# A change to a kernel

A Trainium2 kernel in raw Bass for eight cores. Each change is traced through the code before it is run; then its result is given, and at the end why.

## The inputs

From the reference program:

~~~python
D_MODEL = 1024
BATCH = 8
SEQ = 2048
DEPTH = 1
CTX_LEN = 256
GRID_W = 64
H_A = 8
DN_A = 64
DR_A = 32
DV_A = 64
W_A = H_A * DV_A
Q_LORA = 256
KV_LORA = 128
ROPE_FREQS = DR_A // 4
ROPE_BASE = 10000.0
Q_BLOCK = 128
H_B = 4
DH_B = 128
W_B = H_B * DH_B
QKV_BS = 4
N_QKV_BLK = W_B // QKV_BS
CONV_W = 3
CHUNK = 64
W_MIX = W_A + W_B
N_IN = Q_LORA + KV_LORA + DR_A + W_A + 3 * W_B
SPLITS = (Q_LORA,
          Q_LORA + KV_LORA,
          Q_LORA + KV_LORA + DR_A,
          Q_LORA + KV_LORA + DR_A + W_A,
          Q_LORA + KV_LORA + DR_A + W_A + W_B,
          Q_LORA + KV_LORA + DR_A + W_A + 2 * W_B)
ALPHA = (2.0 * DEPTH) ** 0.25
BETA = (8.0 * DEPTH) ** -0.25
LN_EPS = 1e-5
RMS_EPS = 1e-6
def setup_inputs(seed: int = 0) -> dict:
    key = jax.random.key(seed)
    ks = jax.random.split(key, 32)
    L = DEPTH
    f32 = jnp.float32
    def nrm(k, shape, s):
        return jax.random.normal(k, shape, f32) * s
    f_bias = jnp.linspace(3.0, 6.0, H_B, dtype=f32)
    b_gate = jnp.concatenate([nrm(ks[20], (L, H_B), 0.1),
                              f_bias + nrm(ks[21], (L, H_B), 0.1),
                              nrm(ks[22], (L, H_B), 0.1),
                              f_bias + nrm(ks[23], (L, H_B), 0.1)], axis=-1)
    return {
        "x": nrm(ks[0], (BATCH, SEQ, D_MODEL), 1.0),
        "c": nrm(ks[1], (BATCH, D_MODEL), 1.0),
        "ctx": nrm(ks[2], (BATCH, CTX_LEN, D_MODEL), 1.0),
        "c_ctx": nrm(ks[3], (D_MODEL,), 1.0),
        "ln_in_g": 1.0 + nrm(ks[4], (D_MODEL,), 0.02),
        "ln_in_b": nrm(ks[5], (D_MODEL,), 0.02),
        "w_ada": nrm(ks[6], (L, D_MODEL, 3 * D_MODEL), 0.5 * D_MODEL ** -0.5),
        "b_ada": nrm(ks[7], (L, 3 * D_MODEL), 0.02),
        "w_in": nrm(ks[8], (L, D_MODEL, N_IN), D_MODEL ** -0.5),
        "g_qa": 1.0 + nrm(ks[9], (L, Q_LORA), 0.02),
        "w_qb": nrm(ks[10], (L, Q_LORA, H_A * (DN_A + DR_A)), Q_LORA ** -0.5),
        "g_kva": 1.0 + nrm(ks[11], (L, KV_LORA), 0.02),
        "w_kvb": nrm(ks[12], (L, KV_LORA, H_A * (DN_A + DV_A)), KV_LORA ** -0.5),
        "conv_w": nrm(ks[13], (L, CONV_W, W_B), CONV_W ** -0.5),
        "conv_b": nrm(ks[14], (L, W_B), 0.02),
        "w_mq": nrm(ks[15], (L, N_QKV_BLK, QKV_BS, QKV_BS), QKV_BS ** -0.5),
        "w_mk": nrm(ks[16], (L, N_QKV_BLK, QKV_BS, QKV_BS), QKV_BS ** -0.5),
        "w_mv": nrm(ks[17], (L, N_QKV_BLK, QKV_BS, QKV_BS), QKV_BS ** -0.5),
        "w_gate": nrm(ks[18], (L, 3 * W_B, 4 * H_B), (3 * W_B) ** -0.5),
        "b_gate": b_gate,
        "mh_g": 1.0 + nrm(ks[24], (L, W_B), 0.02),
        "skip": 1.0 + nrm(ks[25], (L, W_B), 0.02),
        "w_out": nrm(ks[26], (L, W_MIX, D_MODEL), BETA * W_MIX ** -0.5),
        "ln_g": 1.0 + nrm(ks[27], (L, D_MODEL), 0.02),
        "ln_b": nrm(ks[28], (L, D_MODEL), 0.02),
    }
~~~

## The kernel

This version passes the check below. Parts that the changes do not touch are left out, as marked.

~~~python
import numpy as np
from contextlib import ExitStack
import concourse.bass as bass
import concourse.mybir as mybir
from concourse.bass_utils import run_bass_kernel_spmd
F32 = mybir.dt.float32
BF16 = mybir.dt.bfloat16
AF = mybir.ActivationFunctionType
ALU = mybir.AluOpType
D = 1024
T_LAT = 2048
T_CTX = 256
T_ALL = T_LAT + T_CTX
NT = T_ALL // 128
LN_EPS = 1e-5
RMS_EPS = 1e-6
ALPHA = 2.0 ** 0.25
ATT_SCALE = 96.0 ** -0.5
NV = 115
V_GIN, V_BIN, V_BADA, V_CW, V_CB, V_MHG, V_SKIP, V_GQA, V_GKVA, V_WM = 0, 8, 16, 40, 52, 56, 60, 64, 66, 67
C_QA, C_KVA, C_KR, C_ZA, C_XM, C_OM, C_ZM = 0, 256, 384, 416, 928, 1440, 1952
BLOCKS = [(0, 256)] + [(256 + 512 * j, 512) for j in range(4)]
class Eng:
    def __init__(self, e):
        self.e = e
        self.seen = {}
    def wait_ge(self, sem, val):
        if val > self.seen.get(sem.name, 0):
            self.e.wait_ge(sem, val)
            self.seen[sem.name] = val
# ... lines 31 to 37 left out
def build_nc():
# ... lines 39 to 41 left out
        return nc.dram_tensor(name, list(shape), dt, kind="ExternalOutput" if out else "ExternalInput").ap()
# ... lines 43 to 45 left out
    vecs_d = dram("vecs", [128, NV])
# ... lines 47 to 58 left out
    def sbx(stack, name, shape, dt=F32):
        return stack.enter_context(nc.sbuf_tensor(name, list(shape), dt))
    def sb(name, shape, dt=F32):
        return sbx(es, name, shape, dt)
    def sem(name):
        return es.enter_context(nc.semaphore(name))
# ... lines 65 to 69 left out
    ones_b = sb("ones_b", [128, 128], BF16)
    vecs = sb("vecs_sb", [128, NV])
# ... lines 72 to 80 left out
    qnT = sb("qnT", [128, 2, T_LAT], BF16)
    kvnT = sb("kvnT", [128, T_ALL], BF16)
    Kh = [sb("Kh%d" % i, [128, T_ALL], BF16) for i in range(2)]
# ... lines 84 to 86 left out
    rope2 = sb("rope2", [128, T_LAT])
    sm = ExitStack()
    Ktm = sbx(sm, "Ktm", [128, NT, 4, 128], BF16)
    Vtm = sbx(sm, "Vtm", [128, NT, 4, 130], BF16)
    gts = sbx(sm, "gts", [128, NT, 16])
    wqk = sbx(sm, "wqk", [128, 4, 128], BF16)
    WBa = sbx(sm, "WBa", [128, 8, 512], BF16)
# ... lines 94 to 104 left out
    wsm = [vecs[:, V_WM + 16 * i:V_WM + 16 * i + 16].rearrange("p (h o) -> p h o", o=4) for i in range(3)]
    BD = sbx(sm2, "BD", [128, 32, 4])
    dcw = sbx(sm2, "dcw", [128, 3, 4, 128], BF16)
    wxm = rope2[:].bitcast(BF16).rearrange("p (k n) -> p k n", n=512)
    xt = [qnT[:, 0, :].bitcast(F32), qnT[:, 1, :].bitcast(F32),
          extra[:, 0:4, :].rearrange("p a b -> p (a b)").bitcast(F32),
          extra[:, 4:8, :].rearrange("p a b -> p (a b)").bitcast(F32),
          Kh[0][:, 0:2 * D].bitcast(F32), Kh[1][:, 0:2 * D].bitcast(F32)]
    xn = [xn2[0], xn2[1], kvnT[:, 0:D], kvnT[:, D:2 * D]]
# ... lines 114 to 116 left out
    wadag = [qnT[:].rearrange("p a (b n) -> p (a b) n", n=1024), extra[:].rearrange("p (a b) n -> p a (b n)", b=2)]
# ... lines 118 to 120 left out
    def ntile(j):
        return BLOCKS[j][1] // 128
# ... lines 123 to 138 left out
    for kind, j, f in groups:
# ... lines 140 to 142 left out
    d_vecs, d_cc, d_bgb, d_wg, d_wxm = sem("d_vecs"), sem("d_cc"), sem("d_bgb"), sem("d_wg"), [sem("d_wxm%d" % i) for i in range(2)]
    d_wada = [sem("d_wada%d" % i) for i in range(6)]
    d_xt = [sem("d_xt%d" % i) for i in range(6)]
    d_wba = sem("d_wba")
    p_const, p_set, p_bd = sem("p_const"), sem("p_set"), sem("p_bd")
    a_scc, v_ada, v_AB = sem("a_scc"), sem("v_ada"), sem("v_AB")
    v_ln, a_rs, v_xn = sem("v_ln"), sem("a_rs"), sem("v_xn")
    t_tr, a_uT, v_uT = sem("t_tr"), sem("a_uT"), sem("v_uT")
    v_wbd, v_dcw = sem("v_wbd"), sem("v_dcw")
    t_ring, a_ring, v_ring = sem("t_ring"), sem("a_ring"), sem("v_ring")
    def xcols(j):
        t0, N = BLOCKS[j]
        return t0, N, xcol(t0)
    with nc.Block() as block:
        @block.sync
        def _(eng):
# ... lines 159 to 165 left out
            eng.dma_start(out=vecs[:], in_=vecs_d).then_inc(d_vecs, 16)
# ... lines 167 to 174 left out
        def _(eng):
# ... lines 176 to 178 left out
            eng.memset(ones_b[:], 1.0).then_inc(p_const, 1)
# ... lines 180 to 330 left out
        def _(eng):
# ... lines 332 to 334 left out
            def rstd(i0, i1, done):
                e.wait_ge(v_ln, 6 * i1)
                st = stats[:, 2 * i0:2 * i1, 1]
                eng.activation(out=st, in_=st, func=AF.Ln, bias=LN_EPS).then_inc(a_rs, 1)
                e.wait_ge(a_rs, done + 1)
                eng.activation(out=st, in_=st, func=AF.Exp, scale=-0.5).then_inc(a_rs, 1)
            def gather(i):
                for hh in range(2):
                    e.wait_ge(t_tr, 2 * i + 1 + hh)
                    m = eng.activation(out=uT[:, 4 * hh:4 * hh + 4, i * 256:(i + 1) * 256], in_=ps_t[i % 2][hh], func=AF.Copy)
                m.then_inc(a_uT, 1)
            def v_tokens(j):
                t0, N, c0 = xcols(j)
                for f in range(0, ntile(j), 2):
                    g = gno["v", j, f]
                    e.wait_ge(t_ring, g + 1)
                    eng.activation(out=Vtm[:, t0 // 128 + f, :, 0:128], in_=RING[g % 4].rearrange("p (h n) -> p h n", n=128),
                                   func=AF.Copy).then_inc(a_ring, 1)
            def k_tokens(j):
                t0, N, c0 = xcols(j)
                for f in range(0, ntile(j), 2):
                    g = gno["k", j, f]
                    e.wait_ge(t_ring, g + 1)
                    eng.activation(out=Ktm[:, t0 // 128 + f, :, :].rearrange("p h n -> p (h n)"), in_=RING[g % 4].bitcast(BF16)[:, 0:512], func=AF.Copy).then_inc(a_ring, 1)
# ... lines 359 to 363 left out
            for j in range(7):
# ... lines 365 to 369 left out
                if j < 5:
                    t0, N, c0 = xcols(j)
                    for f in (0, 2):
                        g = gno["x", j, f]
                        e.wait_ge(t_ring, g + 1)
                        eng.activation(out=xmT[:, f, c0:c0 + N], in_=RING[g % 4][:, 0:N], func=AF.Copy).then_inc(a_ring, 1)
                if 1 <= j < 6:
                    t0, N, c0 = xcols(j - 1)
                    e.wait_ge(d_vecs, 16)
                    for f in range(4):
                        g = gno["c", j - 1, f]
                        e.wait_ge(t_ring, g + 1)
                        eng.activation(out=xcT[:, f, t0:t0 + N], in_=RING[g % 4][:, 0:N], func=AF.Silu,
                                       bias=vecs[:, V_CB + f:V_CB + f + 1]).then_inc(a_ring, 1)
# ... lines 384 to 387 left out
        def _(eng):
# ... lines 389 to 398 left out
            def normalise(i):
                e.wait_ge(a_rs, 2 * i + 2 if i < 3 else 8 + 2 * ((i - 3) // 2))
                e.wait_ge(t_tr, 2 * (i - 2) + 2)
                for t in range(2):
                    ti = 2 * i + t
                    eng.tensor_scalar(out=xn[ti % 4], in0=xt[ti % 6], scalar1=stats[:, ti, 0:1], scalar2=stats[:, ti, 1:2],
                                      op0=ALU.subtract, op1=ALU.mult).then_inc(v_xn, 1)
            def modulate(j):
                jj = 1 if j == 0 else 0
                t0, N = BLOCKS[j]
                e.wait_ge(a_uT, halves(j)[-1] + 1)
                for c in range(8):
                    m = eng.tensor_scalar(out=uT[:, c, t0:t0 + N], in0=uT[:, c, t0:t0 + N],
                                          scalar1=AB[:, jj, 0, c:c + 1], scalar2=AB[:, jj, 1, c:c + 1],
                                          op0=ALU.mult, op1=ALU.add)
# ... lines 414 to 422 left out
            for i in range(3):
                for h in range(4):
                    eng.tensor_tensor(out=wbd[i][:, h, :].rearrange("p (g o) -> p g o", o=4), in0=BD[:],
                                      in1=wsm[i][:, h, :].unsqueeze(1).to_broadcast([128, 32, 4]),
                                      op=ALU.mult).then_inc(v_wbd, 1)
            normalise(0)
            normalise(1)
# ... lines 430 to 433 left out
            normalise(2)
            e.wait_ge(p_const, 3)
            for j in range(3):
                for f in range(4):
                    eng.tensor_scalar(out=dcw[:, j, f, :], in0=ident_f[:],
                                      scalar1=vecs[:, V_CW + j * 4 + f:V_CW + j * 4 + f + 1], scalar2=None,
                                      op0=ALU.mult).then_inc(v_dcw, 1)
# ... lines 441 to 443 left out
            eng.tensor_scalar(out=wqk[:].rearrange("p h n -> p (h n)"), in0=bk, scalar1=128.0 ** -0.5, scalar2=None,
                              op0=ALU.mult).then_inc(v_ring, 1)
            bk = done("ada", 0, 0)
            av = ada[:, 0:16, :]
            bias = vecs[:, V_BADA:V_BADA + 16].unsqueeze(2).to_broadcast([128, 16, 2])
            for c in range(4):
                e.wait_ge(v_ada, c)
                m = eng.tensor_tensor(out=av, in0=bk[:, c * 32:c * 32 + 32].rearrange("p (n b) -> p n b", b=2),
                                      in1=bias if c == 0 else av, op=ALU.add)
                m.then_inc(v_ada if c < 3 else v_ring, 1)
            e.wait_ge(v_ring, 6)
            eng.tensor_scalar(out=t1[:], in0=ada[:, 8:16, :].rearrange("p c b -> p b c"), scalar1=1.0, scalar2=None,
                              op0=ALU.add).then_inc(v_AB, 1)
            e.wait_ge(v_AB, 1)
            for a, vv in ((0, V_GIN), (1, V_BIN)):
                eng.tensor_tensor(out=AB[:, :, a, :], in0=t1[:], in1=vecs[:, vv:vv + 8].unsqueeze(1).to_broadcast([128, 2, 8]),
                                  op=ALU.mult).then_inc(v_AB, 1)
            e.wait_ge(v_AB, 3)
            eng.tensor_tensor(out=AB[:, :, 1, :], in0=AB[:, :, 1, :], in1=ada[:, 0:8, :].rearrange("p c b -> p b c"),
                              op=ALU.add).then_inc(v_AB, 1)
# ... lines 464 to 467 left out
            for j in range(7):
# ... lines 469 to 473 left out
                for f in (1, 3):
# ... lines 475 to 478 left out
                    if j < 3:
                        normalise(2 * j + 3 + f // 2)
# ... lines 481 to 485 left out
                if j == 6:
                    bk = done("gate", 0, 0)
                    eng.tensor_tensor(out=ada[:, 16:24, :], in0=bk[:, 0:16].rearrange("p (n b) -> p n b", b=2),
                                      in1=vecs[:, V_BADA + 16:V_BADA + 24].unsqueeze(2).to_broadcast([128, 8, 2]),
                                      op=ALU.add).then_inc(v_ring, 1)
                if j >= 2:
                    t0, N, c0 = xcols(j - 2)
                    bk = done("g", j - 2, 0)
                    eng.tensor_tensor(out=gts[:, t0 // 128:(t0 + N) // 128, :],
                                      in0=bk[:, 0:N // 8].rearrange("p (t n) -> p t n", n=16),
                                      in1=bgb[:].unsqueeze(1).to_broadcast([128, N // 128, 16]), op=ALU.add).then_inc(v_ring, 1)
                    for f in range(1, ntile(j - 2), 2):
                        bk = done("k", j - 2, f)
                        eng.tensor_copy(out=Ktm[:, t0 // 128 + f, :, :].rearrange("p h n -> p (h n)"), in_=bk.bitcast(BF16)[:, 0:512]).then_inc(v_ring, 1)
    sm2.close()
    WBb = sbx(sm, "WBb", [128, 8, 512], BF16)
    lft = sbx(sm, "lft", [128, NT, 2, 4])
    lf = sbx(sm, "lf", [128, 2, NT, 4])
    bend = sbx(sm, "bend", [128, 2, NT, 4])
    gt = sbx(sm, "gt", [128, 2, NT, 4])
    wt = sbx(sm, "wt", [128, 2, NT, 4])
    Et = sbx(sm, "Et", [128, 2, NT, 4])
    Vw = [sbx(sm, "Vw%d" % i, [128, 4, 130], BF16) for i in range(2)]
    qf = [sbx(sm, "qf%d" % i, [128, 4, 128], BF16) for i in range(2)]
    S0m = [sbx(sm, "S0m%d" % i, [128, 4, 128], BF16) for i in range(2)]
# ... lines 511 to 519 stand in the diff
    gts5 = gts[:].rearrange("p t (d a b) -> p d a t b", d=2, a=2)
    rope = extra[:].rearrange("p a b -> p (a b)").bitcast(F32)
    SWAP = ((0, 8), (8, 0), (16, 24), (24, 16))
    bX, bY = bank_of[0], bank_of[1]
    PB = [bank_of[2], bank_of[3]]
    pnum = pair[2][:].rearrange("p (h n) -> p h n", n=256)
    pupd = pair[3][:].rearrange("p (h n) -> p h n", n=256)
    chunks = [(1, ti) for ti in [1, 0] + list(range(NT - 1, 1, -1))] + [(0, ti) for ti in range(NT)]
    NC = len(chunks)
# ... lines 529 to 537 stand in the diff
    cost = {"stk": 1, "stq": 2}
    costs = [cost.get(kind, 4 if b == 0 else 8) for kind, b, f in projs]
    pfree, np_ = [], {"a": 0, "v": 0}
    for kind, b, f in projs:
        w = "v" if kind == "kr" else "a"
        np_[w] += 1
        pfree.append((w, np_[w]))
    pno = {k: g for g, k in enumerate(projs)}
    def plan():
        yield "tables", 0
        todo = list(range(len(projs)))
        for _ in range(3):
            yield "proj", todo.pop(0)
        yield "state", 0
        for n in range(NC):
# ... lines 553 to 559 left out
            for _ in range((k + 1) // 2):
                yield "proj", todo.pop(0)
            if n + 1 < NC:
                yield "state", n + 1
            for _ in range(k // 2):
                yield "proj", todo.pop(0)
        while todo:
            yield "proj", todo.pop(0)
    def lat_cols(b):
        return uT[:, :, BLOCKS[b][0]:BLOCKS[b][0] + 512]
    OM = {1: extra[:, 0:4, :], 2: extra[:, 4:8, :], 3: lat_cols(1)[:, 4:8, :], 4: lat_cols(2)[:, 0:4, :]}
    ZM = {2: lat_cols(1)[:, 0:4, :], 3: lat_cols(2)[:, 4:8, :], 4: lat_cols(3)[:, 0:4, :]}
    def zm_at(b, cc):
        if b == 1:
            return uT[:, cc // 2:8:2, (cc % 2) * 128:(cc % 2) * 128 + 128]
        return ZM[b][:, :, cc * 128:cc * 128 + 128]
    d_rope = [sem("d_rope%d" % a) for a in range(2)]
    d_watt = sem("d_watt")
    d_wom, d_wzm = sem("d_wom"), sem("d_wzm")
    d_wq, d_wkv = [sem("d_wq%d" % i) for i in range(4)], sem("d_wkv")
    d_rope2, d_kr = [sem("d_ropeb%d" % i) for i in range(4)], sem("d_kr")
# ... lines 581 to 590 stand in the diff
        return 3 * b + 1 if b > 0 else 0
    with nc.Block() as block:
        @block.sync
        def _(eng):
            for a in range(2):
                eng.dma_start(out=rope[64 + 32 * a:96 + 32 * a, :], in_=rope_d[a]).then_inc(d_rope[a], 16)
            e = Eng(eng)
            e.wait_ge(v_nrm, n_q(4))
            for i in range(4):
                eng.dma_start(out=rope2[32 * i:32 * i + 32, :], in_=rope_d[i % 2]).then_inc(d_rope2[i], 16)
            e.wait_ge(v_rope, 8)
            for i, lo in ((0, 96), (1, 64), (1, 96)):
                eng.dma_start(out=Kh[i][lo:lo + 32, :], in_=Kh[0][64:96, :]).then_inc(d_kr, 16)
        @block.gpsimd
        def _(eng):
            e = Eng(eng)
            eng.dma_start(out=WBb[:], in_=win_v[:, :, C_ZA:C_ZA + 512]).then_inc(d_watt, 16)
            e.wait_ge(a_tab, 4)
            def weigh(n):
                dd, ti = chunks[n]
                if n >= 2:
                    e.wait_ge(t_u, n - 1)
                    e.wait_ge(t_num, nlat[n - 2])
                eng.tensor_tensor(out=Vw[n % 2][:, :, 0:129], in0=Vtm[:, ti, :, 0:129],
                                  in1=wt[:, dd, ti, :].unsqueeze(2).to_broadcast([128, 4, 129]), op=ALU.mult).then_inc(p_vw, 1)
            def project(g):
                kind, b, f = projs[g]
                t0, N = BLOCKS[b]
                if kind in ("kv", "q"):
                    c = 2 if kind == "kv" else f
                    e.wait_ge(a_pj, pfree[g][1])
                    if kind == "kv" and b >= 1:
# ... lines 623 to 629 stand in the diff
                    src = wqb_d.rearrange("(c p) (t a n) -> p c t a n", p=128, a=2, n=96)
                    c, a = i // 4, (i // 2) % 2
                    if i % 2 == 0:
                        eng.dma_start(out=wq[:, c, :, 64 * a:64 * a + 64], in_=src[:, c, :, a, 0:64]).then_inc(d_wq[2 * c], 16)
                    else:
                        eng.dma_start(out=wq[:, c, :, 128 + 64 * a:160 + 64 * a], in_=src[:, c, :, a, 64:96]).then_inc(d_wq[2 * c + 1], 16)
                else:
                    eng.dma_start(out=wkv[:, i - 8, :, :],
                                  in_=wkvb_d.rearrange("p (h n) -> p h n", n=128)[:, :, 64 * (i - 8):64 * (i - 8) + 64]).then_inc(d_wkv, 16)
            for what, n in plan():
                if what == "state":
                    if n == 0:
                        weigh(0)
                    if n + 1 < NC:
                        weigh(n + 1)
                elif what == "proj":
                    project(n)
                    if n == len(projA) + 2:
                        e.wait_ge(t_pj, len(projA))
                        eng.dma_start(out=WBa[:], in_=win_v[:, :, C_OM:C_OM + 512]).then_inc(d_wom, 16)
                    if n == len(projA) + len(projB) + 1:
                        e.wait_ge(t_pj, len(projA) + len(projB))
                        eng.dma_start(out=WBb[:], in_=win_v[:, :, C_ZM:C_ZM + 512]).then_inc(d_wzm, 16)
                    if 0 <= n - len(projA) - 3 < 10:
                        attention_weights(n - len(projA) - 3)
        @block.tensor
        def _(eng):
            e = Eng(eng)
            def tables():
                e.wait_ge(v_tab, 1)
                for dd in range(2):
                    eng.matmul(pair[2][:, 72 * dd:72 * dd + 72], lhsT=tri_f[:, dd, :], rhs=lf[:, dd, :, :].rearrange("p t b -> p (t b)"),
                               start=True, stop=True)
                eng.matmul(pair[2][:, 144:288], lhsT=ones_f[:], rhs=lf[:].rearrange("p d t b -> p (d t b)"), start=True,
                           stop=True).then_inc(t_tab, 1)
            def project(g):
                kind, b, f = projs[g]
                t0, N = BLOCKS[b]
                bk = PB[g % 2]
                if g >= 2:
# ... lines 670 to 679 stand in the diff
                if kind == "om":
                    e.wait_ge(d_wom, 16)
                    for k in range(8):
                        m = eng.matmul(bk[:], lhsT=uT[:, k, t0 + f * 128:t0 + f * 128 + 128], rhs=WBa[:, k, :], start=(k == 0), stop=(k == 7))
                    m.then_inc(t_pj, 1)
                    return
                if kind == "kr":
                    e.wait_ge(v_watt, 4)
                    W = WBa[:, :, 320:448]
                elif kind in ("za", "zm"):
                    e.wait_ge(d_watt if kind == "za" else d_wzm, 16)
                    W = WBb[:, :, 128 * f:128 * f + 128]
                else:
                    e.wait_ge(d_wba, 16)
                    W = WBa[:, :, 256:384] if kind == "kv" else WBa[:, :, 128 * f:128 * f + 128]
                for k in range(8):
                    m = eng.matmul(bk[:, 0:N], lhsT=W[:, k, :], rhs=uT[:, k, t0:t0 + N], start=(k == 0), stop=(k == 7))
                m.then_inc(t_pj, 1)
# ... lines 698 to 729 left out
            for what, n in plan():
# ... lines 731 to 734 left out
                elif what == "qk":
                    qk(n)
                elif what == "state":
                    state(n)
                elif what == "out":
                    out(n)
        @block.scalar
        def _(eng):
            e = Eng(eng)
            def tables():
                eng.activation(out=lft[:].rearrange("p t d b -> p d t b"), in_=gts5[:, :, 1, :, :], func=AF.Exp, scale=-1.0).then_inc(a_tab, 1)
                e.wait_ge(a_tab, 1)
                eng.activation(out=lft[:], in_=lft[:], func=AF.Ln, bias=1.0).then_inc(a_tab, 1)
                e.wait_ge(v_tab, 2)
                eng.activation(out=Et[:], in_=bend[:], func=AF.Exp).then_inc(a_tab, 1)
                e.wait_ge(v_tab, 4)
                eng.activation(out=wt[:], in_=wt[:], func=AF.Exp).then_inc(a_tab, 1)
                eng.activation(out=gt[:], in_=gt[:], func=AF.Exp).then_inc(a_tab, 1)
            def project(g):
                kind, b, f = projs[g]
                t0, N = BLOCKS[b]
                bk = PB[g % 2]
                if kind == "kr":
                    return
# ... lines 759 to 771 stand in the diff
                    eng.activation(out=ycatT[:, f, t0 - 256:t0 - 256 + N], in_=bk, func=AF.Silu).then_inc(a_pj, 1)
                elif kind == "om":
                    e.wait_ge(v_rope, 8)
                    eng.activation(out=OM[b][:, f, :], in_=bk, func=AF.Tanh, scale=0.5).then_inc(a_pj, 1)
                elif b == 1:
                    eng.activation(out=uT[:, 2 * f:2 * f + 2, 0:256], in_=bk.rearrange("p (a t) -> p a t", a=2),
                                   func=AF.Silu).then_inc(a_pj, 1)
                else:
                    eng.activation(out=ZM[b][:, f, :], in_=bk, func=AF.Silu).then_inc(a_pj, 1)
            def qk(n):
                L, p = nlat[n], n % 2
                e.wait_ge(t_qk, L)
                if n >= 2:
                    e.wait_ge(t_num, nlat[n - 2])
                eng.activation(out=qf[p][:].rearrange("p h t -> p (h t)"), in_=bY, func=AF.Copy).then_inc(a_qk, 1)
            def state(n):
                if n + 1 < NC and lat[n + 1]:
                    dd, ti = chunks[n + 1]
                    e.wait_ge(v_st, n + 1)
                    e.wait_ge(t_num, nlat[n - 1])
                    for h in range(4):
                        m = eng.activation(out=Cs[(n + 1) % 2][:, h, 0:129], in_=Cst[:, h, 0:129], func=AF.Copy,
                                           scale=Et[:, dd, ti, h:h + 1])
                    m.then_inc(a_cs, 1)
            for what, n in plan():
                if what == "tables":
                    tables()
                elif what == "proj":
                    project(n)
                elif what == "qk":
                    qk(n)
                elif what == "state":
                    state(n)
        @block.vector
# ... lines 806 to 813 stand in the diff
                e.wait_ge(t_tab, 1)
                flat = "p d t b -> p (d t b)"
                eng.tensor_copy(out=bend[:].rearrange(flat), in_=pair[2][:, 144:288]).then_inc(v_tab, 1)
                e.wait_ge(v_tab, 2)
                eng.tensor_tensor(out=gt[:].rearrange(flat), in0=bend[:].rearrange(flat), in1=pair[2][:, 0:144],
                                  op=ALU.subtract).then_inc(v_tab, 1)
                e.wait_ge(v_tab, 3)
                eng.tensor_tensor(out=wt[:], in0=gt[:], in1=gts5[:, :, 0, :, :], op=ALU.add).then_inc(v_tab, 1)
                e.wait_ge(d_wba, 16)
                for to, fr in SWAP:
                    eng.tensor_copy(out=WBa[:, :, 416 + to:424 + to], in_=WBa[:, :, C_KR + fr:C_KR + fr + 8]).then_inc(v_watt, 1)
            def project(g):
                kind, b, f = projs[g]
                t0, N = BLOCKS[b]
                l0 = t0 - 256
                bk = PB[g % 2]
                if kind == "kr":
                    e.wait_ge(t_pj, g + 1)
                    if b == 0:
                        eng.tensor_copy(out=Kh[0][64:96, 0:N], in_=bk[64:96, 0:N]).then_inc(v_pj, 1)
                        return
                    for a in range(2):
                        e.wait_ge(d_rope[a], 16)
# ... lines 837 to 854 stand in the diff
                if lat[n]:
                    L = nlat[n]
                    e.wait_ge(t_s0, L)
                    if n >= 2:
                        e.wait_ge(t_num, nlat[n - 2])
                    eng.tensor_tensor(out=S0m[n % 2][:], in0=bX.rearrange("p (h t) -> p h t", t=128),
                                      in1=tri_b[:, dd, :].unsqueeze(1).to_broadcast([128, 4, 128]), op=ALU.mult).then_inc(v_s0m, 1)
                e.wait_ge(t_u, n + 1)
                e.wait_ge(a_cs, nlat[n])
                e.wait_ge(v_st, n)
                if n in (0, 18):
                    eng.tensor_copy(out=Cst[:, :, 0:129], in_=pupd[:, :, 0:129]).then_inc(v_st, 1)
                    return
                for h in range(4):
                    m = eng.scalar_tensor_tensor(out=Cst[:, h, 0:129], in0=Cst[:, h, 0:129], scalar=Et[:, dd, ti, h:h + 1],
                                                 in1=pupd[:, h, 0:129], op0=ALU.mult, op1=ALU.add)
                m.then_inc(v_st, 1)
            def out(n):
# ... lines 873 to 878 left out
                eng.scalar_tensor_tensor(out=d[:, 0, :], in0=den, scalar=-1.0, in1=gt[:, dd, ti, :], op0=ALU.mult, op1=ALU.max).then_inc(v_dn, 1)
# ... lines 880 to 883 left out
                e.wait_ge(v_dn, 3 * L)
                if dd == 1:
                    eng.tensor_tensor(out=hs, in0=pnum[:, :, 0:128], in1=d[:, 2, :].unsqueeze(2).to_broadcast([128, 4, 128]),
                                      op=ALU.mult).then_inc(v_h, 1)
                    return
                e.wait_ge(v_h, NT - 2)
                for h in range(4):
                    m = eng.scalar_tensor_tensor(out=hs[:, h, :], in0=pnum[:, h, 0:128], scalar=d[:, 2, h:h + 1], in1=hs[:, h, :],
                                                 op0=ALU.mult, op1=ALU.add)
                m.then_inc(v_h, 1)
            for what, n in plan():
                if what == "tables":
# ... lines 896 to 901 stand in the diff
                    out(n)
    sm.close()
    swo = ExitStack()
    wout = sbx(swo, "wout", [128, 8, D], BF16)
    gA = sbx(swo, "gA", [128, D])
    bhl = sbx(swo, "bhl", [128, D], BF16)
    xres = [sbx(swo, "xres%d" % i, [128, D]) for i in range(2)]
    nmr = sbx(swo, "nmr", [128, NT])
    gate_t = uT[:, :, T_ALL - 256:T_ALL].bitcast(F32)
    sa = ExitStack()
    Kn = [sbx(sa, "Kn%d" % i, [128, T_ALL], BF16) for i in range(2)]
    Qp = [[sbx(sa, "Q%d%d" % (i, a), [128, 512], BF16) for a in range(2)] for i in range(2)]
# ... lines 914 to 923 left out
    Kp = [[Kh[0], Kh[1]], [Kn[0], Kn[1]]]
# ... lines 925 to 929 left out
    def add(kind, *k):
        steps.append(("aux", len(aux)))
        aux.append((kind,) + k)
    for i in range(5):
        add("k", 0, i)
    add("qn", 0, 0)
    add("qr", 0, 0)
    for g in range(18 * 16 + 2):
        P, r = g // 18, g % 18
        if g == 2:
            for i in range(5):
                add("v", 0, i)
# ... lines 942 to 947 left out
        if P < 16:
# ... lines 949 to 952 left out
            if r == 2 and P >= 1:
                add("mix", P - 1)
            if r == 3 and P >= 1:
                steps.append(("div", P - 1))
            if r in (4, 6) and P < 15:
                add("qn" if r == 4 else "qr", (P + 1) // 4, (P + 1) % 4)
            if r in (10, 12, 14) and mine[(10, 12, 14).index(r):]:
                add(*mine[(10, 12, 14).index(r)])
# ... lines 961 to 968 left out
    add("mix", 15)
# ... lines 970 to 976 left out
    d_wout, d_kn = sem("d_wout"), sem("d_kn")
    d_gsc, d_gate, d_gA, d_brow = sem("d_gsc"), sem("d_gate"), sem("d_gA"), sem("d_brow")
    d_res, p_prep = [sem("d_res%d" % i) for i in range(2)], sem("p_prep")
    v_nmr = sem("v_nmr")
    p_set2, p_wq = sem("p_set2"), sem("p_wq")
    t_aux, v_aux, a_aux = sem("t_aux"), sem("v_aux"), sem("a_aux")
    t_sc, a_exp, t_pv = sem("t_sc"), sem("a_exp"), sem("t_pv")
    v_end, p_end = sem("v_end"), sem("p_end")
    p_mx, v_mx, a_mx, v_xh, p_y = sem("p_mx"), sem("v_mx"), sem("a_mx"), sem("v_xh"), sem("p_y")
    def values(copy, i, **kw):
        kind, hp, q = aux[i]
# ... lines 988 to 990 left out
    with nc.Block() as block:
        @block.sync
        def _(eng):
            for K in Kn:
                for lo in (64, 96):
                    eng.dma_start(out=K[lo:lo + 32, :], in_=Kh[0][64:96, :]).then_inc(d_kn, 16)
# ... lines 997 to 1006 left out
        def _(eng):
# ... lines 1008 to 1016 left out
            def divide(P):
                hp, qs = P // 4, slice((P % 4) * 512, (P % 4) * 512 + 512)
                e.wait_ge(v_end, 5 * P + 5)
                eng.tensor_tensor(out=ycatT[:, hp, qs], in0=Oz[:], in1=rden[:], op=ALU.mult).then_inc(p_end, 1)
            def mix1(c):
# ... lines 1022 to 1024 left out
                eng.tensor_scalar(out=xw[:], in0=OM[b][:, cc, :].rearrange("p (h n) -> p h n", n=128), scalar1=1.0, scalar2=1.0,
                                  op0=ALU.mult, op1=ALU.add).then_inc(p_mx, 1)
                e.wait_ge(p_mx, 3 * c + 1)
                eng.tensor_tensor(out=xw[:], in0=xw[:], in1=ycatT[:, 4:8, cs], op=ALU.mult).then_inc(p_mx, 1)
                e.wait_ge(v_aux, vdone[ano["mix", c - 1]] if c else 0)
                for h in range(4):
                    m = eng.tensor_scalar(out=xs[:, h, :], in0=xcT[:, h, 256 + c * 128:384 + c * 128],
                                          scalar1=vecs[:, V_SKIP + h:V_SKIP + h + 1], scalar2=1.0, op0=ALU.mult,
                                          op1=ALU.mult)
                m.then_inc(p_mx, 1)
            def mix(c):
# ... lines 1036 to 1038 left out
                eng.tensor_tensor(out=ycatT[:, 4:8, c * 128:c * 128 + 128], in0=y1[:], in1=zm_at(b, cc),
                                  op=ALU.mult).then_inc(p_y, 1)
            def prepare(n):
                if n == 0:
                    e.wait_ge(d_gA, 16)
                    eng.tensor_scalar(out=gA[:], in0=gA[:], scalar1=ALPHA, scalar2=1.0, op0=ALU.mult, op1=ALU.mult).then_inc(p_prep, 1)
                elif n == 1:
                    e.wait_ge(d_brow, 16)
                    eng.tensor_scalar(out=xres[1][:], in0=xres[1][:], scalar1=ALPHA, scalar2=1.0, op0=ALU.mult, op1=ALU.mult).then_inc(p_prep, 1)
                elif n < 7:
# ... lines 1049 to 1051 left out
                    elif n == 3:
                        eng.tensor_tensor(out=xres[1][:], in0=xres[1][:], in1=bhl[:], op=ALU.subtract).then_inc(p_prep, 1)
                    elif n == 4:
                        eng.tensor_scalar(out=bhl[:], in0=bhl[:], scalar1=ident_f[:, 0:1], scalar2=1.0, op0=ALU.mult, op1=ALU.mult).then_inc(p_prep, 1)
                    elif n == 5:
                        eng.tensor_scalar(out=xres[1][:], in0=xres[1][:], scalar1=ident_f[:, 1:2], scalar2=1.0, op0=ALU.mult, op1=ALU.mult).then_inc(p_prep, 1)
                    else:
                        eng.tensor_tensor(out=bhl[:], in0=bhl[:], in1=xres[1][:], op=ALU.add).then_inc(p_prep, 1)
                elif n < 15:
# ... lines 1061 to 1064 left out
                    eng.tensor_tensor(out=wk, in0=wk, in1=gate_t, op=ALU.mult).then_inc(p_prep, 1)
                elif n < 19:
                    i = (n - 15) // 2
                    if n % 2:
                        e.wait_ge(d_res[i], 16)
                        e.wait_ge(v_nmr, 1)
                        eng.tensor_scalar(out=xres[i][:], in0=xres[i][:], scalar1=stats[:, 2 + i, 1:2], scalar2=nmr[:, 2 + i:3 + i],
                                          op0=ALU.mult, op1=ALU.add).then_inc(p_prep, 1)
                    else:
                        e.wait_ge(p_prep, n)
                        eng.tensor_tensor(out=xres[i][:], in0=xres[i][:], in1=gA[:], op=ALU.mult).then_inc(p_prep, 1)
            for what, n in steps:
                if what == "aux" and aux[n][0] == "mix":
                    mix(aux[n][1])
                elif what == "div":
                    divide(n)
                elif what == "mix1":
                    mix1(n)
                elif what == "prep":
                    prepare(n)
        @block.tensor
        def _(eng):
            e = Eng(eng)
            def auxiliary(i):
# ... lines 1089 to 1097 left out
                elif kind == "k":
                    hp, b = aux[i][1:]
                    t0, N = BLOCKS[b]
                    e.wait_ge(d_wkv, 32)
                    m = eng.matmul(bk[:, 0:N], lhsT=wkv[:, 0, 2 * hp:2 * hp + 2, :].rearrange("p a n -> p (a n)"), rhs=kvnT[:, t0:t0 + N], start=True, stop=True)
                elif kind == "v":
                    hp, q = aux[i][1:]
                    for tt in range(4 * q, min(4 * q + 4, NT)):
                        o = 128 * (tt % 4)
                        m = eng.matmul(bk[:, o:o + 128], lhsT=kvnT[:, tt * 128:tt * 128 + 128],
                                       rhs=wkv[:, 1, 2 * hp:2 * hp + 2, :].rearrange("p a n -> p (a n)"), start=True, stop=True)
                else:
# ... lines 1110 to 1114 left out
                    for c in range(2):
                        m = eng.matmul(bk, lhsT=wq[:, c, hp, lo:lo + 128], rhs=qnT[:, c, qb * 512:qb * 512 + 512], start=(c == 0), stop=(c == 1))
# ... lines 1117 to 1148 left out
            for what, n in steps:
                if what == "aux":
                    auxiliary(n)
                elif what == "score":
                    score(n)
                elif what == "pv":
                    product(n)
        @block.scalar
        def _(eng):
            e = Eng(eng)
            def auxiliary(i):
# ... lines 1160 to 1162 left out
                if kind == "k":
                    t0, N = BLOCKS[q]
                    eng.activation(out=Kp[0][1][0:64, t0:t0 + N], in_=bk[64:128, 0:N], func=AF.Copy).then_inc(a_aux, 1)
                else:
                    values(eng.activation, i, func=AF.Copy).then_inc(a_aux, 1)
            for what, n in steps:
                if what == "aux" and aux[n][0] in ("k", "v") and aux[n][1] == 0:
                    auxiliary(n)
                elif what == "score":
                    e.wait_ge(t_sc, n + 1)
                    e.wait_ge(t_pv, n - 2)
                    eng.activation(out=PT[n % 3][:].rearrange("p k t -> p (k t)"), in_=SC[n % 2][:], func=AF.Exp, scale=ATT_SCALE).then_inc(a_exp, 1)
                elif what == "mix3":
                    rs = mvm[n % 2][:, :, 1]
                    e.wait_ge(v_mx, 2 * n + 2)
                    eng.activation(out=rs, in_=rs, func=AF.Ln, bias=4.0 * LN_EPS).then_inc(a_mx, 1)
                    e.wait_ge(a_mx, 2 * n + 1)
                    eng.activation(out=rs, in_=rs, func=AF.Exp, scale=-0.5).then_inc(a_mx, 1)
        @block.vector
        def _(eng):
# ... lines 1183 to 1185 left out
            eng.scalar_tensor_tensor(out=nmr[:], in0=stats[:, :, 0], scalar=-1.0, in1=stats[:, :, 1], op0=ALU.mult,
                                     op1=ALU.mult).then_inc(v_nmr, 1)
            def auxiliary(i):
# ... lines 1189 to 1193 left out
                if kind == "k":
                    hp, b = aux[i][1:]
                    t0, N = BLOCKS[b]
# ... lines 1197 to 1200 left out
                elif kind == "v":
                    e.wait_ge(t_pv, 72 * (aux[i][1] - 1))
                    m = values(eng.tensor_copy, i)
                elif kind == "qn":
# ... lines 1205 to 1209 left out
                elif kind == "qr":
# ... lines 1211 to 1213 left out
                    for a in range(2):
                        r = slice(64 * a, 64 * a + 64)
                        m = eng.tensor_tensor(out=Qp[P % 2][a][64:128, :], in0=bk[r, :], in1=rope2[r, qs], op=ALU.mult)
                else:
# ... lines 1218 to 1220 left out
                    for h in range(4):
                        m = eng.scalar_tensor_tensor(out=y1[:, h, :], in0=bk.bitcast(BF16)[:, h * 128:h * 128 + 128],
                                                     scalar=vecs[:, V_MHG + h:V_MHG + h + 1], in1=xs[:, h, :], op0=ALU.mult, op1=ALU.add)
                m.then_inc(v_aux, 1)
            def end(j):
# ... lines 1226 to 1231 left out
                eng.tensor_tensor(out=Oz[r, :], in0=ACC[a][r, :], in1=ycatT[r, hp, qs], op=ALU.mult).then_inc(v_end, 1)
# ... lines 1233 to 1245 left out
            def mix4(c):
# ... lines 1247 to 1249 left out
                for h in range(4):
                    m = eng.tensor_scalar(out=xh[:, h, :], in0=xw[:, h, :], scalar1=mv[:, h, 0:1], scalar2=mv[:, h, 1:2],
                                          op0=ALU.subtract, op1=ALU.mult)
                m.then_inc(v_xh, 1)
            for what, n in steps:
                if what == "aux":
                    auxiliary(n)
                elif what == "end":
                    end(n)
                elif what == "div":
                    divide(n)
                elif what == "mix2":
                    mix2(n)
                elif what == "mix4":
# ... lines 1264 to 1273 left out
    d_lng, d_lnb = sem("d_lng"), sem("d_lnb")
    d_xin = [sem("d_xin%d" % i) for i in range(8)]
    d_out = [sem("d_out%d" % i) for i in range(3)]
    a_xn, p_res, t_out = sem("a_xn"), sem("p_res"), sem("t_out")
    v_pre, v_bn, v_mv, a_rso, v_dev = sem("v_pre"), sem("v_bn"), sem("v_mv"), sem("a_rso"), sem("v_dev")
    a_sc, p_xo = sem("a_sc"), sem("p_xo")
    with nc.Block() as block:
# ... lines 1281 to 1301 left out
        def _(eng):
            e = Eng(eng)
            def residual(lt):
                e.wait_ge(a_xn, lt - 1)
                eng.tensor_tensor(out=xin[lt % 8][:], in0=xin[lt % 8][:], in1=gA[:], op=ALU.mult).then_inc(p_res, 1)
            residual(2)
            for lt in range(16):
# ... lines 1309 to 1312 left out
                eng.tensor_tensor(out=xo[lt % 3][:], in0=xo[lt % 3][:], in1=lnb[:], op=ALU.add).then_inc(p_xo, 1)
        @block.tensor
        def _(eng):
            e = Eng(eng)
            for lt in range(16):
                cs = slice(lt * 128, (lt + 1) * 128)
                for hf in range(2):
# ... lines 1320 to 1322 left out
                    eng.matmul(pt, lhsT=ones_b[:], rhs=bhl[:, HS[hf]], start=True, stop=False)
# ... lines 1324 to 1327 left out
        def _(eng):
            e = Eng(eng)
            def standardise(lt):
                xb, ti = lt % 8, lt + 2
                e.wait_ge(d_xin[xb], 16 * (lt // 8 + (lt % 8 >= 2)))
                eng.activation(out=xin[xb][:], in_=xin[xb][:], func=AF.Identity, scale=stats[:, ti, 1:2],
                               bias=nmr[:, ti:ti + 1]).then_inc(a_xn, 1)
            standardise(2)
            standardise(3)
            for lt in range(16):
# ... lines 1338 to 1341 left out
                eng.activation(out=rs, in_=rs, func=AF.Ln, bias=LN_EPS).then_inc(a_rso, 1)
                e.wait_ge(a_rso, 2 * lt + 1)
                eng.activation(out=rs, in_=rs, func=AF.Exp, scale=-0.5).then_inc(a_rso, 1)
                e.wait_ge(a_rso, 2 * lt + 2)
                e.wait_ge(v_dev, 2 * lt + 2)
                eng.activation(out=xo[lt % 3][:], in_=xo[lt % 3][:], func=AF.Copy, scale=rs).then_inc(a_sc, 1)
        @block.vector
        def _(eng):
            e = Eng(eng)
            for lt in range(16):
                mv = mvo[lt % 2]
                for hf in range(2):
# ... lines 1354 to 1356 left out
                    eng.tensor_tensor(out=pt, in0=pt, in1=xin[lt % 8][:, HS[hf]], op=ALU.add).then_inc(v_pre, 1)
# ... lines 1358 to 1366 left out
                for hf in range(2):
                    eng.scalar_tensor_tensor(out=xo[lt % 3][:, HS[hf]], in0=OBANK[lt % 4][hf], scalar=mv[:, 0:1], in1=lng[:, HS[hf]],
                                             op0=ALU.subtract, op1=ALU.mult).then_inc(v_dev, 1)
# ... lines 1370 to 1391 left out
def make_in_maps(inp, ncores=8):
    rope = _rope_tables()
    rows = np.ascontiguousarray(np.stack([inp["ln_in_g"], inp["ln_in_b"], inp["ln_g"][0], inp["ln_b"][0]]).astype(np.float32))
    vecs = np.ascontiguousarray(np.concatenate(
# ... lines 1396 to 1399 left out
    assert vecs.shape == (128, NV)
    maps = []
    for b in range(ncores):
        cc = np.stack([inp["c"][b], inp["c_ctx"]], axis=-1)
        ccT = np.ascontiguousarray(cc.reshape(8, 128, 2).transpose(1, 0, 2)).astype(np.float32)
        maps.append(dict(
            x=np.ascontiguousarray(inp["x"][b]), ctx=np.ascontiguousarray(inp["ctx"][b]), ccT=ccT, vecs=vecs,
# ... lines 1407 to 1422 left out
~~~

## The check

Each version is built for the chip and then run in the instruction-level simulator with its race detector on. The run must end, and the outputs must be finite and agree with the reference within bounds. A version can fail by a data race, a semaphore race, a deadlock, NaN or inf, wrong values, a read of memory that it has not written, or a refusal by the build. The simulator fills memory that was never written with NaN and refuses most reads of bytes that still belong to an earlier tile.

## Change 1, to the kernel above

~~~diff
--- before.py
+++ after.py
@@ -511,9 +511,8 @@
     Cst = sbx(sm, "Cst", [128, 4, 130])
     Cs = [sbx(sm, "Cs%d" % i, [128, 4, 130], BF16) for i in range(2)]
     dn = [sbx(sm, "dn%d" % i, [128, 3, 4]) for i in range(2)]
-    onesq = sbx(sm, "onesq", [128, 128], BF16)
-    onesk = sbx(sm, "onesk", [128, 128], BF16)
-    raw = rope2[:, 0:1536].rearrange("p (c n) -> p c n", n=512)
+    raw1 = sbx(sm, "raw1", [128, 3, 512])
+    raw = [rope2[:, 0:1536].rearrange("p (c n) -> p c n", n=512), raw1[:]]
     sq = wq[:].rearrange("p c t n -> p (c t n)")[:, 0:1536].rearrange("p (c n) -> p c n", n=512)
     rst = [rope2[:, 1536:2048], wkv[:].rearrange("p i h n -> p (i h n)").bitcast(F32)]
     rtm = [Kh[1][:, 1024 * i:1024 * i + 1024].bitcast(F32) for i in range(2)]
@@ -529,9 +528,9 @@
     lat = [ti >= 2 for dd, ti in chunks]
     nlat = [sum(lat[:n + 1]) for n in range(NC)]
     projA = [("kv", 0, 0), ("kr", 0, 0), ("stk", 0, 0)]
+    projB = [("za", b, f) for b in range(1, 5) for f in range(4)]
     for b in range(1, 5):
-        projA += [("kv", b, 0), ("q", b, 0), ("q", b, 1), ("kr", b, 0), ("stk", b, 0), ("stq", b, 0)]
-    projB = [("za", b, f) for b in range(1, 5) for f in range(4)]
+        projA += [("kv", b, 0), ("q", b, 0), projB.pop(0), ("q", b, 1), ("kr", b, 0), projB.pop(0), ("stk", b, 0), ("stq", b, 0)]
     projC = [(kind, b, f) for kind, b in (("om", 1), ("om", 2), ("zm", 1), ("zm", 2), ("om", 3), ("om", 4), ("zm", 3), ("zm", 4))
              for f in range(4)]
     projs = projA + projB + projC
@@ -581,10 +580,10 @@
     a_tab, v_tab, t_tab = sem("a_tab"), sem("v_tab"), sem("t_tab")
     p_vw, t_qk, a_qk, t_s0, v_s0m = sem("p_vw"), sem("t_qk"), sem("a_qk"), sem("t_s0"), sem("v_s0m")
     t_u, v_st, a_cs, t_num, v_dn, v_h = sem("t_u"), sem("v_st"), sem("a_cs"), sem("t_num"), sem("v_dn"), sem("v_h")
-    v_watt, v_set, t_pj, a_pj, v_pj = sem("v_watt"), sem("v_set"), sem("t_pj"), sem("a_pj"), sem("v_pj")
+    v_watt, t_pj, a_pj, v_pj = sem("v_watt"), sem("t_pj"), sem("a_pj"), sem("v_pj")
     p_sq, a_rst, v_nrm, v_rope = sem("p_sq"), sem("a_rst"), sem("v_nrm"), sem("v_rope")
     def n_sq(b):
-        return 0 if b == 0 else 3 * b - 2
+        return 0 if b <= 0 else 3 * b - 2
     def n_kv(b):
         return 0 if b < 0 else 1 if b == 0 else 3 * b - 1
     def n_q(b):
@@ -623,7 +622,7 @@
                         e.wait_ge(t_pj, pno["stk", b - 1, 0] + 1)
                     if kind == "q" and b >= 2:
                         e.wait_ge(t_pj, pno["stq", b - 1, 0] + 1)
-                    eng.tensor_tensor(out=sq[:, c, 0:N], in0=raw[:, c, 0:N], in1=raw[:, c, 0:N], op=ALU.mult).then_inc(p_sq, 1)
+                    eng.tensor_tensor(out=sq[:, c, 0:N], in0=raw[b % 2][:, c, 0:N], in1=raw[b % 2][:, c, 0:N], op=ALU.mult).then_inc(p_sq, 1)
             def attention_weights(i):
                 e.wait_ge(v_nrm, n_q(4))
                 if i < 8:
@@ -670,10 +669,9 @@
                     w, val = pfree[g - 2]
                     e.wait_ge(a_pj if w == "a" else v_pj, val)
                 if kind in ("stk", "stq"):
-                    e.wait_ge(v_set, 2)
                     e.wait_ge(p_sq, n_sq(b) + (1 if kind == "stk" else 3))
                     for c in ((2,) if kind == "stk" else (0, 1)):
-                        m = eng.matmul(bk[:, 0:N], lhsT=(onesk if kind == "stk" else onesq)[:], rhs=sq[:, c, 0:N], start=c in (0, 2),
+                        m = eng.matmul(bk[:, 0:N], lhsT=ones_b[:], rhs=sq[:, c, 0:N], start=c in (0, 2),
                                        stop=c in (1, 2))
                     m.then_inc(t_pj, 1)
                     return
@@ -759,13 +757,14 @@
                 e.wait_ge(t_pj, g + 1)
                 if kind in ("kv", "q"):
                     c = 2 if kind == "kv" else f
-                    e.wait_ge(v_nrm, n_kv(b - 1) if kind == "kv" else n_q(b - 1))
-                    e.wait_ge(p_sq, n_sq(b))
-                    eng.activation(out=raw[:, c, 0:N], in_=bk[:, 0:N], func=AF.Copy).then_inc(a_pj, 1)
+                    e.wait_ge(v_nrm, n_kv(b - 2) if kind == "kv" else n_q(b - 2))
+                    e.wait_ge(p_sq, n_sq(b - 1))
+                    eng.activation(out=raw[b % 2][:, c, 0:N], in_=bk[:, 0:N], func=AF.Copy).then_inc(a_pj, 1)
                 elif kind in ("stk", "stq"):
                     r = rst[0 if kind == "stk" else 1]
                     e.wait_ge(v_nrm, n_kv(b - 1) if kind == "stk" else n_q(b - 1))
-                    eng.activation(out=r[:, 0:N], in_=bk[:, 0:N], func=AF.Ln, bias=RMS_EPS).then_inc(a_pj, 1)
+                    eng.activation(out=r[:, 0:N], in_=bk[:, 0:N], func=AF.Ln, bias=RMS_EPS,
+                                   scale=1.0 / (128 if kind == "stk" else 256)).then_inc(a_pj, 1)
                     e.wait_ge(a_pj, pfree[g][1])
                     eng.activation(out=r[:, 0:N], in_=r[:, 0:N], func=AF.Exp, scale=-0.5).then_inc(a_rst, 1)
                 elif kind == "za":
@@ -806,8 +805,6 @@
         def _(eng):
             e = Eng(eng)
             def tables():
-                eng.memset(onesq[:], 1.0 / 256.0).then_inc(v_set, 1)
-                eng.memset(onesk[:], 1.0 / 128.0).then_inc(v_set, 1)
                 e.wait_ge(a_tab, 2)
                 eng.tensor_scalar(out=lf[:].rearrange("p d t b -> p t d b"), in0=lft[:], scalar1=-1.0, scalar2=None,
                                   op0=ALU.mult).then_inc(v_tab, 1)
@@ -837,18 +834,23 @@
                     e.wait_ge(v_rope, 2 * b - 2)
                     eng.tensor_tensor(out=rtm[0][64:96, :], in0=bk[64:96, :], in1=rope[64:96, l0:l0 + N], op=ALU.mult).then_inc(v_rope, 1)
                     eng.tensor_tensor(out=rtm[1][64:96, :], in0=bk[96:128, :], in1=rope[96:128, l0:l0 + N], op=ALU.mult).then_inc(v_pj, 1)
+            def normalise(g):
+                kind, b, f = projs[g]
+                t0, N = BLOCKS[b]
+                l0 = t0 - 256
+                if kind == "kr" and b >= 1:
                     e.wait_ge(v_rope, 2 * b - 1)
                     e.wait_ge(v_pj, pfree[g][1])
                     eng.tensor_tensor(out=Kh[0][64:96, t0:t0 + N], in0=rtm[0][64:96, :], in1=rtm[1][64:96, :],
                                       op=ALU.add).then_inc(v_rope, 1)
                 elif kind == "stk":
                     e.wait_ge(a_rst, 1 if b == 0 else 2 * b)
-                    eng.scalar_tensor_tensor(out=kvnT[:, t0:t0 + N], in0=raw[:, 2, 0:N], scalar=vecs[:, V_GKVA:V_GKVA + 1],
+                    eng.scalar_tensor_tensor(out=kvnT[:, t0:t0 + N], in0=raw[b % 2][:, 2, 0:N], scalar=vecs[:, V_GKVA:V_GKVA + 1],
                                              in1=rst[0][:, 0:N], op0=ALU.mult, op1=ALU.mult).then_inc(v_nrm, 1)
                 elif kind == "stq":
                     e.wait_ge(a_rst, 2 * b + 1)
                     for c in range(2):
-                        eng.scalar_tensor_tensor(out=qnT[:, c, l0:l0 + N], in0=raw[:, c, 0:N], scalar=vecs[:, V_GQA + c:V_GQA + c + 1],
+                        eng.scalar_tensor_tensor(out=qnT[:, c, l0:l0 + N], in0=raw[b % 2][:, c, 0:N], scalar=vecs[:, V_GQA + c:V_GQA + c + 1],
                                                  in1=rst[1][:, 0:N], op0=ALU.mult, op1=ALU.mult).then_inc(v_nrm, 1)
             def state(n):
                 dd, ti = chunks[n]
@@ -896,6 +898,8 @@
                     tables()
                 elif what == "proj":
                     project(n)
+                    if n >= 2:
+                        normalise(n - 2)
                 elif what == "state":
                     state(n)
                 elif what == "out":
~~~

### Trace

1. The hunks in order:
   - Hunk 1 drops `onesq`/`onesk` (2 × 256 B), adds `raw1` [128,3,512] fp32 and makes `raw` a list of two.
   - Hunk 2 moves eight `za` projections into `projA`.
   - Hunk 3 drops `v_set`; `n_sq(b)` is 0 for b <= 0.
   - Hunk 4 has the gpsimd square read `raw[b % 2]`.
   - Hunk 5 has the `stk`/`stq` matmuls use `ones_b` and drops the `v_set` wait.
   - Hunk 6 has the scalar engine write `raw[b % 2]` under waits one block older, and puts the mean into the `Ln` scale.
   - Hunk 7 removes the two memsets.
   - Hunk 8 splits the `kr` add and the `stk`/`stq` scaling into `normalise(g)`.
   - Hunk 9 calls `normalise(n - 2)` after `project(n)`.

2. Space. `raw1` costs 3·512·4 = 6144 B per partition; the removed tiles give back 512 B, so growth is 5632 B. Sizes inferred from indexing:
   - Long-lived: uT 36864, ycatT 32768, xcT 18432, qnT 8192, kvnT 4608, Kh 9216, extra 8192, rope2 8192, wq 4096, wkv 2048, sum 132608.
   - Constants: ident_f 512, a bf16 identity 256, ones_f 512, ones_b 256, vecs 460, tri_f 1024, tri_b 512, stats 144, ada 192, sum 3868.
   - `sm`: Ktm 18432, Vtm 18720, gts 1152, wqk 1024, WBa and WBb 16384, six tables 3456, Vw 2080, qf 2048, S0m 2048, Cst 2080, Cs 2080, dn 96, sum 69600.

   With `raw1` that is 212220 B. The Trainium skill's SBUF page gives 224 − 16, about 208 KiB, as usable. About 600 B remain, but several declarations are left out (lines 72 to 80 and 84 to 86), so the total cannot be settled. This stays an open risk without a printed line that proves overflow.

3. The new order. g = 0..2 is kv0, kr0, stk0. Block b starts at g = 8b − 5 with kv, q0, za, q1, kr, za, stk, stq. Block 1 is g 3..10, block 4 is g 27..34. So `len(projA)` = 35 and `projB` keeps eight (g 35..42). The pops consume `za` for b = 1 and 2 and never empty the list early. `pno` and `pfree` are built from the final `projs`, so the indices follow.

4. Weights for early `za`. At g = 5 the tensor engine runs `e.wait_ge(d_watt if kind == "za" else d_wzm, 16)`; the WBb DMA is the first gpsimd instruction. WBb is overwritten at n = 44 after `t_pj >= 43`, when all sixteen `za` are done. WBa is overwritten at n = 37 after `t_pj >= 35`, after every kv, q and kr. Both hold.

5. Early `za` output goes to `ycatT[:, f, ...]` with f in 0..3. The printed block 2 lines use that half nowhere else, and its uT reads precede every `OM`/`ZM` overwrite, which begins at g ≥ 43. The definition of `hs` is left out; the later mix reads `ycatT[:, 4:8]`, consistent with the other half.

6. Could raw be overwritten while still in use? Block 2 rewrites `raw[0]`. Its kv waits `v_nrm >= n_kv(0)` = 1 and `p_sq >= n_sq(1)` = 1: the stk0 scaling and the kv0 square, the only readers of block 0. Block 3 rewrites `raw[1]`: kv waits `v_nrm >= n_kv(1)` = 2, q waits `n_q(1)` = 4, and `p_sq >= n_sq(2)` = 4, exactly the three squares of block 1 after the first. Block 4 waits 5, 7 and 7. The vector increments run stk0 = 1, stk1 = 2, stq1 = 3 and 4, stk2 = 5, which agrees. For b = 0, `n_sq(-1)` = 0 thanks to the `<=`; for b = 1, `n_q(-1)` = 0 and `raw[1]` has no earlier use. Closed by these values.

7. The single `sq`. The gpsimd kv at block b waits for `pno["stk", b - 1, 0] + 1`; q waits for `stq` of b − 1 from b = 2. Tensor `stk` waits `n_sq(b) + 1`: for b = 2 that is 5, the kv2 square; `stq` waits 7, the q1 square. The gpsimd order kv, q0, q1 gives exactly these counts. Writes before reads and reads before rewrites are both ordered.

8. The single `rst` pair. `stk` of b waits `n_kv(b - 1)` and `stq` waits `n_q(b - 1)`, both unchanged, so the previous scaling has finished. Within a block, `Ln` increments `a_pj`, the `Exp` waits `pfree[g][1]`, then `a_rst` runs 1 for stk0, 2b and 2b + 1, which `normalise` waits for. In place and ordered.

9. Delayed kr. For kr1 at g = 8, the products land in `rtm`; `normalise(8)` runs at n = 10, waits `v_rope >= 1` and `v_pj >= 2`, and brings `v_rope` to 2. kr2 at g = 16 − 1 = 15 waits `v_rope >= 2` before rewriting `rtm`. The last, kr4 at g = 31, is added at n = 33 and brings `v_rope` to 8, which sync and `om` want. The PSUM bank is released by `v_pj` at the second product, and the delayed add touches only SBUF. No bank is read late.

10. Does the lag drop an item or form a cycle? The last statistic, g = 34, is normalised at n = 36, well before the end near n = 74. stk4 is at 33, normalised at n = 35. Scalar stk at g needs the scaling of g − 8, which the vector issues at step g − 6, earlier in the common plan. Scalar kv needs squares and scalings of blocks two back, all earlier too. Vector `normalise(n - 2)` waits only on scalar work of step n − 2. Tensor waits point to g − 2 or to squares of earlier steps. Every wait named here points backward in the same `plan()`, so no cycle appears among them. The lines computing k are left out; the multiset of costs is the same.

11. The statistics. `ones_b` is set to 1.0 in the first block with `p_const`, and it remains the operand of the last block's matmuls, so it lives throughout. The scale 1/128 or 1/256 with `bias=RMS_EPS` gives `Ln(mean + eps)`, since the Trainium skill's ScalarE page has `func(scale * in + bias)`; the value matches the former 1/128 and 1/256 weights, both powers of two. The `v_set` wait and its memsets go together.

12. Late DMAs. `attention_weights` waits `v_nrm >= n_q(4)` = 13, reached at vector step 36, while gpsimd asks at n = 38. By 13 the reads of `wq` (sq) and `wkv` (rst[1]) are over, because the scaling follows the statistics that consumed sq. The rope2 reload waits the same 13, covering `raw[0]` and `rst[0]`.

13. Weighing. Buffers, counts and plan order all agree. The riskiest new access is the scalar write of `raw[b % 2]` two blocks on, closed by `e.wait_ge(p_sq, n_sq(b - 1))` with the `v_nrm` wait. The remaining doubt is the SBUF total of step 2, which could make the build refuse the kernel. The forecast is a pass.

Verdict before the run: it passes the check (chance of passing: 85 in 100).

### Result

The version passed the check. It also gave the right result on a Trainium2 chip.

## Why change 1 passed

A near version failed with a data race:

~~~text
RaceCondition: Serialization hazard (Pool instruction with Q7 core 4 reading SBUF partitions 64-79 then Pool instruction with Q7 core 0 reading SBUF partitions 64-79): the earlier instruction is Pool instruction #38 and engine Pool is only synchronized with Pool instructions through #36 when the current instruction issues; two Q7 cores both reading, or both writing, the same 16 SBUF partitions at the same time can corrupt data and hang the Pool engine (seen on trn2 hardware). Make the Pool engine wait for the earlier instruction's completion before it issues the current one.
Earlier instruction:
[cut]
~~~

From that version to this one (the hunks that bear on the fault; 4 others are left out):

~~~diff
--- before.py
+++ after.py
@@ -624,12 +624,4 @@
                         e.wait_ge(t_pj, pno["stq", b - 1, 0] + 1)
                     eng.tensor_tensor(out=sq[:, c, 0:N], in0=raw[b % 2][:, c, 0:N], in1=raw[b % 2][:, c, 0:N], op=ALU.mult).then_inc(p_sq, 1)
-            def rotate(g):
-                kind, b, f = projs[g]
-                t0, N = BLOCKS[b]
-                if kind == "kr" and b >= 1:
-                    e.wait_ge(v_rope, b)
-                    e.wait_ge(v_pj, pfree[g][1])
-                    eng.tensor_tensor(out=Kh[0][64:96, t0:t0 + N], in0=rtm[0][64:96, :], in1=rtm[1][64:96, :],
-                                      op=ALU.add).then_inc(p_rope, 1)
             def attention_weights(i):
                 e.wait_ge(v_nrm, n_q(4))
@@ -652,6 +644,4 @@
                 elif what == "proj":
                     project(n)
-                    if n >= 1:
-                        rotate(n - 1)
                     if n == len(projA) + 2:
                         e.wait_ge(t_pj, len(projA))
@@ -849,5 +839,10 @@
                 t0, N = BLOCKS[b]
                 l0 = t0 - 256
-                if kind == "stk":
+                if kind == "kr" and b >= 1:
+                    e.wait_ge(v_rope, 2 * b - 1)
+                    e.wait_ge(v_pj, pfree[g][1])
+                    eng.tensor_tensor(out=Kh[0][64:96, t0:t0 + N], in0=rtm[0][64:96, :], in1=rtm[1][64:96, :],
+                                      op=ALU.add).then_inc(v_rope, 1)
+                elif kind == "stk":
                     e.wait_ge(a_rst, 1 if b == 0 else 2 * b)
                     eng.scalar_tensor_tensor(out=kvnT[:, t0:t0 + N], in0=raw[b % 2][:, 2, 0:N], scalar=vecs[:, V_GKVA:V_GKVA + 1],
~~~

The riskiest new access is the scalar write of `raw[b % 2]` two blocks on. It is kept right by `e.wait_ge(p_sq, n_sq(b - 1))` and the `v_nrm` wait: block 3, for example, rewrites `raw[1]` only after `p_sq` reaches 4 and `v_nrm` reaches 2 (kv) or 4 (q).

The other sensitive place is the rotary add, which hunk 8 of the change moves into `normalise`. There it stays on the vector engine. The near version issued it on Pool as `rotate`, with operands starting at partition 64. By the settled rule Q7 cores are counted from the operand's start, so core 0 reads partitions 64-79. The square and `weigh` start at partition 0, so there core 4 reads 64-79. The message names exactly that pair: core 4, then core 0, with Pool synchronized through #36 while #38 is the earlier instruction. `rotate` waited on `v_rope` and `v_pj`, both vector semaphores; it had no wait on `p_sq` or `p_vw`. The text that names #38 is cut; likely it is a square or a `weigh`.

In the passing version every printed Pool compute instruction of this block starts at partition 0, so each core keeps its own 16 partitions. The rule comes from the message and that settled fact.

The trace in hindsight. Steps 6 to 8 decided it: the `raw`, `sq` and `rst` counts recount correctly.

Step 9 is false in "kr1 at g = 8" and "`normalise(8)` runs at n = 10": kr1 is g = 7, added at n = 9; its semaphore values hold.

Step 10 is false twice. "needs the scaling of g − 8" fails for stk1: g = 9 needs stk0 at g = 2, scaled at n = 4. "waits only on scalar work" fails for the kr add, which waits on `v_rope` and `v_pj`. Its list of tensor waits is also incomplete: `project` waits on `v_watt` and on the weight-DMA semaphores such as `d_wom` and `d_wzm` as well. None of these reverses an order.

Steps 2, 5 and 10 rested partly on left-out lines. The pass settles that the SBUF total fits and that the plan does not deadlock. The trace did not compare Q7 start partitions on Pool.

To carry over. When an elementwise instruction on a partition slice is moved to or from Pool, count its Q7 cores from each operand's start partition and compare with the neighbouring Pool instructions. Where different cores read the same 16 partitions, look for a Pool wait on the earlier one's completion.
